# A change to a kernel

A Trainium2 kernel in raw Bass. Each change is traced through the code before it is run; then its result is given, and at the end why.

## The inputs

From the reference program:

~~~python
D_MODEL = 1024
BATCH = 1
SEQ = 512
DEPTH = 1
CHUNK = 64
RWKV_HEADS = 16
RWKV_HEAD_DIM = 64
RWKV_DIM = RWKV_HEADS * RWKV_HEAD_DIM
DECAY_LORA = 64
ICL_LORA = 64
GATE_LORA = 128
RWKV_COLS = 3 * RWKV_DIM + DECAY_LORA + ICL_LORA + GATE_LORA
RWKV_SPLITS = (RWKV_DIM, 2 * RWKV_DIM, 3 * RWKV_DIM, 3 * RWKV_DIM + DECAY_LORA, 3 * RWKV_DIM + DECAY_LORA + ICL_LORA)
GN_EPS = 64e-5
ATT_HQ = 16
ATT_HKV = 4
ATT_GROUP = ATT_HQ // ATT_HKV
ATT_DH = 64
WINDOW = 128
WINDOW_CHUNKS = WINDOW // CHUNK
Q_COLS = ATT_HQ * ATT_DH
KV_COLS = ATT_HKV * ATT_DH
QKV_COLS = Q_COLS + 2 * KV_COLS
N_BRANCH = 2
GATE_COLS = N_BRANCH * D_MODEL
IN_COLS = RWKV_COLS + QKV_COLS + GATE_COLS
D_FF = 2816
CONV_WIDTH = 3
RMS_EPS = 1e-6
NEG_INF = -1e30
kernel_name = 'hybrid_rwkv7_swa_sink_convffn'
_drawn_inputs = setup_inputs
def setup_inputs(seed: int = 0) -> dict:
    key = jax.random.key(seed)
    ks = jax.random.split(key, 32)
    f32 = jnp.float32
    L = DEPTH
    def nrm(k, shape, scale):
        return jax.random.normal(k, shape, f32) * scale
    return {
        'x': nrm(ks[0], (BATCH, SEQ, D_MODEL), 1.0),
        'norm1_g': 1.0 + nrm(ks[1], (L, D_MODEL), 0.05),
        'w_in': nrm(ks[2], (L, D_MODEL, IN_COLS), D_MODEL ** -0.5),
        'rwkv_mu': jax.random.uniform(ks[3], (L, RWKV_COLS), f32),
        'w0': jax.random.uniform(ks[4], (L, RWKV_DIM), f32, -6.0, 0.0),
        'w2': nrm(ks[5], (L, DECAY_LORA, RWKV_DIM), 0.1),
        'a0': nrm(ks[6], (L, RWKV_DIM), 0.5),
        'a2': nrm(ks[7], (L, ICL_LORA, RWKV_DIM), ICL_LORA ** -0.5),
        'g2': nrm(ks[8], (L, GATE_LORA, RWKV_DIM), GATE_LORA ** -0.5),
        'k_k': 0.85 + nrm(ks[9], (L, RWKV_DIM), 0.05),
        'k_a': 1.0 + nrm(ks[10], (L, RWKV_DIM), 0.05),
        'r_k': nrm(ks[11], (L, RWKV_HEADS, RWKV_HEAD_DIM), 0.1),
        'lnx_w': 1.0 + nrm(ks[12], (L, RWKV_DIM), 0.05),
        'lnx_b': nrm(ks[13], (L, RWKV_DIM), 0.02),
        'b_qkv': nrm(ks[14], (L, QKV_COLS), 0.02),
        'attn_sink': nrm(ks[15], (L, ATT_HQ), 1.0),
        'gate_b': nrm(ks[16], (L, GATE_COLS), 0.1),
        'w_proj_a': nrm(ks[17], (L, RWKV_DIM, D_MODEL), RWKV_DIM ** -0.5),
        'w_proj_b': nrm(ks[18], (L, Q_COLS, D_MODEL), Q_COLS ** -0.5),
        'w_out': nrm(ks[19], (L, D_MODEL, D_MODEL), D_MODEL ** -0.5),
        'norm2_g': 1.0 + nrm(ks[20], (L, D_MODEL), 0.05),
        'w_up': nrm(ks[21], (L, D_MODEL, 2 * D_FF), D_MODEL ** -0.5),
        'conv_w': nrm(ks[22], (L, CONV_WIDTH, 2 * D_FF), CONV_WIDTH ** -0.5),
        'conv_b': nrm(ks[23], (L, 2 * D_FF), 0.02),
        'w_down': nrm(ks[24], (L, D_FF, D_MODEL), D_FF ** -0.5),
        'normf_g': 1.0 + nrm(ks[25], (D_MODEL,), 0.05),
    }
def setup_inputs(seed=0):
    import zlib
    import numpy as np
    out = dict(_drawn_inputs(seed))
    spreads = {}
    factors = {'w2': 4.484,
     'k_k': 4.216,
     'k_a': 3.26,
     'lnx_w': 3.757,
     'lnx_b': 8.0,
     'b_qkv': 4.393,
     'attn_sink': 8.0,
     'gate_b': 4.425,
     'conv_b': 4.033}
    for name, (base, spread) in spreads.items():
        noise = np.random.default_rng([zlib.crc32(name.encode()), seed]).standard_normal(out[name].shape)
        drawn = base * np.exp(spread * noise) if base else spread * noise
        out[name] = __import__('jax').numpy.asarray(drawn.astype(out[name].dtype))
    for name, factor in factors.items():
        out[name] = (out[name] * factor).astype(out[name].dtype)
    return out
~~~

## The kernel

This version passes the check below. Parts that the changes do not touch are left out, as marked.

~~~python
from contextlib import ExitStack, contextmanager
import numpy as np
import concourse.bass as bass
from concourse import mybir
F32 = mybir.dt.float32
F32R = mybir.dt.float32r
F16 = mybir.dt.float16
U32 = mybir.dt.uint32
ALU = mybir.AluOpType
ACT = mybir.ActivationFunctionType
AX = mybir.AxisListType.X
P = 128
T = 512
D = 1024
KT = D // P
NT = T // P
C = 128
HD = 64
PAIRS = 8
DFF = 2816
FT = DFF // P
# ... lines 22 to 26 left out
RKV_TILES = 17
FILL_BANK = (7, 4, 7)
SCORE_BANK = (0, 1, 2, 3, 4, 5, 0, 1)
# ... lines 30 to 35 stand in the diff
FILL_V = N_GATE - N_FILL
N_DOWN = N_UP + 2 * FT
N_END = N_DOWN + FT
RESIDENT = FT - 4
LAST_COLS = (slice(0, 512), slice(512, 768), slice(768, 1024))
SEAM = 640
PARAMS, N_PAR = {}, 0
for _name, _n in (("g1", 8), ("gn2", 8), ("mu", 26), ("w0", 8), ("a0", 8), ("kk", 8), ("ka", 8),
                  ("rk", 8), ("lw", 8), ("lb", 8), ("bq", 12), ("bg", 16),
# ... lines 45 to 52 left out
        self.eng, self.sem, self.base, self.k = eng, sem, 0, 0
# ... lines 54 to 65 left out
def build(nc, x, norm1_g, w_in, rwkv_mu, w0, w2, a0, a2, g2, k_k, k_a, r_k, lnx_w, lnx_b,
          b_qkv, attn_sink, gate_b, w_proj_a, w_proj_b, w_out, norm2_g, w_up, conv_w,
          conv_b, w_down, normf_g, out):
    with ExitStack() as ctx:
        def sb(name, shape, dt=F32):
            return ctx.enter_context(nc.sbuf_tensor(name, shape, dt))
        def sem(name):
            return ctx.enter_context(nc.semaphore(name))
        ident = sb("ident", [P, P])
        ident16 = sb("ident16", [P, P], F16)
        headones = sb("headones", [P, P])
        headmean = sb("headmean", [P, P])
        meancols = sb("meancols", [P, P // NT])
        keycols = sb("keycols", [P, 2 * P // NT])
        krow = sb("krow", [P, P])
# ... lines 81 to 107 left out
        K = 1024
# ... lines 109 to 115 left out
            def take(name, shape, dt=F32):
                t = at(place[0], name, shape, dt)
                place[0] += size(shape, dt)
                assert place[0] <= end, name
                return t
            return take
        XHL, ZR, QR, KVR = 0, 32 * K, 80 * K, 96 * K
        WR = KVR + 2 * 2 * (T + AC) * 4
        xh = at(XHL, "xh", [P, KT, T], F32R)
        xl = at(XHL + 16 * K, "xl", [P, KT, T], F32R)
# ... lines 126 to 132 left out
        rows = at(QR + 4 * K, "rows", [P, 3, P])
        take = taker(WR, arena_bytes)
# ... lines 135 to 146 left out
        take = taker(PREP, arena_bytes)
# ... lines 148 to 152 left out
        bp = take("bp", [P, T])
        kp = take("kp", [P, T])
        shared = PREP + 20 * K + 32
# ... lines 156 to 162 stand in the diff
        take = taker(shared, shared + 10 * K)
        ysq = take("ysq", [P, T])
        q67 = at(shared + 2 * K, "q67", [P, 2, T])
        n1, v1, n2, yy = (take(name, [P, NT, 2, C], F16) for name in ("n1", "v1", "n2", "yy"))
        take = taker(QR, KVR)
# ... lines 168 to 172 left out
        zp = take("zp", [P, P])
# ... lines 174 to 185 stand in the diff
        ybl = at(ZR + 32 * K, "ybl", [P, KT, T], F32R)
# ... lines 187 to 206 left out
        whx = at(XHL + 16 * K, "whx", [P, 2, KT, P], F32R)
# ... lines 208 to 213 stand in the diff
        w_lo = sem("w_lo")
# ... lines 215 to 254 left out
        lora_ps = sem("lora_ps")
# ... lines 256 to 265 stand in the diff
        ops_ready = sem("ops_ready")
        kmod_ready = sem("kmod_ready")
        rk_product = sem("rk_product")
        rk_ready = sem("rk_ready")
# ... lines 270 to 297 left out
        var_ps = sem("var_ps")
        std_ready = sem("std_ready")
        std_ps = sem("std_ps")
        vex_ready = sem("vex_ready")
        rstd_ps = sem("rstd_ps")
        bonus_ps = sem("bonus_ps")
# ... lines 304 to 358 left out
        def _(sp):
            def load(n, b, pieces, reuse=True):
                if reuse:
                    sp.wait_ge(w_lo, n - 3)
                for dst, src in pieces:
                    sp.dma_start(dst, src).then_inc(loaded[b], 16)
# ... lines 365 to 377 left out
            for h in range(2):
                dst = rows[:, 0, h * HD:(h + 1) * HD]
                sp.dma_start(dst[o:o + 8], bqv[h]).then_inc(rows_in, 16)
                sp.dma_start(dst[o + 8:o + 10], bkv[0][h]).then_inc(rows_in, 16)
                sp.dma_start(dst[o + 10:o + 12], bkv[1][h]).then_inc(rows_in, 16)
# ... lines 383 to 415 left out
            with sp.Fori(0, FT // 2) as i:
                for u in range(4):
                    b = (2 + u) % RAW
                    src = w_up_v[:, :, (u % 2) * DFF:][:, :, bass.ts(i * 2 + u // 2, P)]
# ... lines 420 to 432 left out
        def _(pool):
# ... lines 434 to 447 left out
            for i in range(3):
                src = conv_w[0][i].rearrange("(n p) -> n p", p=P)
                dst = rows[(i % 2) * 44:(i % 2) * 44 + 44, 1 + i // 2, :]
                pool.dma_start(dst, src).then_inc(rows_in_pool, 16)
# ... lines 452 to 458 left out
            for b in range(2):
                for u in range(4):
                    g, ii = divmod(u, 2)
                    src = sv[b][g][ii:ii + 1].to_broadcast([HD, 2])
# ... lines 463 to 504 left out
            pool.dma_start(lora[0:HD, :], w2[0]).then_inc(misc_in, 16)
            pool.dma_start(lora[HD:P, :], a2[0]).then_inc(misc_in, 16)
            pool.dma_start(g2s[:, :], g2[0]).then_inc(misc_in, 16)
            def attention_out(c):
                pool.wait_ge(o_done, c + 1)
                cols = slice(c * AC, (c + 1) * AC)
                pool.dma_start(attn[:, :, cols], q[:, :, cols]).then_inc(q_stored, 16)
# ... lines 512 to 518 left out
            def bonus_product(n):
                pool.wait_ge(kmod_ready, n + 1)
                pool.wait_ge(ops_ready, n + 1)
                pool.tensor_tensor(z[:, n + 8, :], z[:, n, :], kmod[:, :], ALU.mult)\
                    .then_inc(rk_product, 1)
            def attention_back(i):
# ... lines 525 to 528 left out
                dst = qb[:, 2 * i:2 * i + 2, :] if i < 3 else q67[:, :, :]
                pool.dma_start(dst, attn[:, 2 * i:2 * i + 2, :]).then_inc(q_back[i], 16)
            for c in range(6):
                attention_out(c)
            pool.wait_ge(scores_ps, 16)
            pool.wait_ge(vwin_in, 8)
            chain(pool.memset(gb[:, :, :, :], 0.0))
            own = gb[:, :, :, 0:C].rearrange("p j h t -> p (j h) t")
# ... lines 537 to 549 stand in the diff
                    for i in range(3):
                        attention_back(i)
# ... lines 552 to 558 stand in the diff
            attention_back(3)
            for u in range(2):
# ... lines 561 to 582 left out
        def _(act):
            chain = Chain(act, act_chain)
            def split(n, b, hb, first=False):
# ... lines 586 to 588 left out
                act.activation(flat(whi[:, hb]), flat(raw[:, b]), ACT.Copy).then_inc(w_hi, 1)
            def split_down(u):
                n = N_DOWN + u
                dst = whx if u in (RESIDENT, RESIDENT + 1) else whi
# ... lines 593 to 605 left out
            for j in range(NT):
                if j == 2:
                    act.wait_ge(par_t, 1)
                    act.activation(par[:, 0:KT], ps[7][:, 0:KT], ACT.Copy).then_inc(g1_ready, 1)
# ... lines 610 to 612 left out
                if j:
                    lo = 0 if j == 1 else j
                    act.activation(stat[:, 4 + lo:5 + j], stat[:, lo:j + 1], ACT.Sqrt,
                                   scale=1.0 / D, bias=eps_col[:, 0:1]).then_inc(x_sq, 1)
            split(0, 0, 0, first=True)
            act.wait_ge(g1_ready, 1)
            for k in range(KT):
                act.wait_ge(x_t, k + 1)
                act.activation(xh[:, k, :], ps[k][:, :], ACT.Copy,
                               scale=col["g1"][:, k:k + 1]).then_inc(xh_ready, 1)
            split(1, 1, 1, first=True)
            act.wait_ge(par_t, 2)
            act.activation(par[:, KT:N_PAR], ps[7][:, KT:N_PAR], ACT.Copy).then_inc(par_ready, 1)
# ... lines 626 to 639 left out
            def biased(dst, n, bank, func, bias):
                act.wait_ge(slot_done, n + 1)
                act.activation(dst, ps[bank][:, :], func, bias=bias).then_inc(ps_free, 1)
# ... lines 643 to 650 left out
            def window(c):
                act.activation(qc[:, :, :], q[:, :, bass.ds(c * AC, AC)], ACT.Copy,
                               scale=HD ** -0.5).then_inc(win_in, 1)
# ... lines 654 to 656 left out
            def values_back(c):
                act.wait_ge(vtok_ps, c + 1)
                act.activation(vtok[:, :, :, :],
                               ps[4][:, 0:2 * P].rearrange("p (g h v) -> p g h v", g=2, h=2),
                               ACT.Copy).then_inc(vtok_ready, 1)
# ... lines 662 to 667 left out
            def pcol(name, n):
                o = PARAMS[name][0] + n
                return par[:, o:o + 1]
            def key_square(n):
                act.activation(ksq[:, n, :], z[:, n + 8, :], ACT.Square, scale=pcol("kk", n))\
                    .then_inc(sq_ready, 1)
# ... lines 674 to 682 stand in the diff
                               bias=whalf[:, n:n + 1]).then_inc(tanh_ready, 1)
            def rate_tanh(n, bank=5):
                act.wait_ge(lora_ps, n * 2 + 2)
                act.activation(t1[:, :], ps[bank][:, :], ACT.Tanh, scale=0.5,
                               bias=ahalf[:, n:n + 1]).then_inc(tanh_ready, 1)
            def exponentials_of(n):
# ... lines 689 to 691 left out
                act.activation(e[:, :, 0:1], cum[:, :, C // 2 - 1:C // 2], ACT.Exp, scale=-1.0)
                act.activation(em[:, :].unsqueeze(2), cum[:, :, C // 2 - 1:C // 2], ACT.Exp)
                act.activation(ei[:, :], t0[:, :], ACT.Exp, scale=-1.0).then_inc(exps_ready, 1)
                table(ACT.Sqrt)
            def norm_square(d):
                act.wait_ge(out_ps, 2 * d + 2)
                act.activation(ysq[:, :], ps[6][:, :], ACT.Square).then_inc(ysq_ready, 1)
                act.activation(ysb[:, :], ps[6][:, :], ACT.Copy, scale=pcol("lw", d))\
# ... lines 700 to 705 stand in the diff
            def fill_out(t):
                n, bank = N_FILL + t, FILL_BANK[t % 3]
                if t < FILL_V:
                    keep(z[:, RKV_TILES + t, :], n, bank, RKV_TILES + t)
# ... lines 710 to 714 left out
            def weights(n):
                split(n, n % RAW, n % HL)
            def token_copies(n):
# ... lines 718 to 720 left out
                act.activation(flat(btok), ps[3][:, :], ACT.Copy).then_inc(tok_ready, 1)
                act.wait_ge(tok_ps, n * 3 + 3)
                act.activation(flat(ktok), ps[1][:, :], ACT.Copy).then_inc(tok_ready, 1)
            def score_copy(n):
                act.wait_ge(g_ready, n * 8 + 4)
                act.activation(n1[:, :, :, :], gb[:, :, :, 0:C], ACT.Copy).then_inc(n1_ready, 1)
            def hi_part(dst, src, i):
                act.activation(flat(dst[:, 2 * i:2 * i + 2]), flat(src[:, 2 * i:2 * i + 2]),
                               ACT.Copy).then_inc(yh_ready, 1)
            def group(t, g):
                return t[:, 2 * g:2 * g + 2].rearrange("p j h t -> p (j h t)")
            def invert(n, d, following):
                def transposed(lv):
                    for g in range(2):
                        act.wait_ge(x_ps, n * (2 * LEVELS - 2) + (2 * lv + g - 1))
                        dst = high_half(group(xx, g), lv)
                        src = high_half(ps[2 * g + 1][:, :], lv)
                        act.activation(dst, src, ACT.Copy).then_inc(x_ready, 1)
                for lv in range(LEVELS):
                    if lv:
# ... lines 741 to 755 stand in the diff
                            decay_tanh(n + 1)
                transposed(LEVELS - 1)
                for g in range(2):
                    act.wait_ge(r_ps, n * 2 + g + 1)
                    act.activation(v1[:, 2 * g:2 * g + 2].rearrange("p j h t -> p (j h t)"),
                                   ps[2 * g][:, :], ACT.Copy).then_inc(r_ready, 1)
                if following:
                    rate_tanh(n + 1)
                    exponentials_of(n + 1)
            def rkv(t):
                n = N_RKV + t
                if t < RKV_TILES - 1:
                    weights(n + 2)
# ... lines 769 to 784 left out
            for t in range(RKV_TILES):
# ... lines 786 to 807 left out
                if t == RKV_TILES - 2:
                    act.wait_ge(consts, 3)
                    key_norm()
                    table(ACT.Tanh)
# ... lines 812 to 818 stand in the diff
            token_copies(0)
            invert(0, None, True)
            for n in range(1, PAIRS):
                following = n < PAIRS - 1
                weights(N_FILL + 3 * n)
                if not following:
# ... lines 825 to 831 left out
                weights(N_FILL + 3 * n + 1)
                token_copies(n)
                invert(n, n - 1, following)
            weights(N_PROJ + 1)
# ... lines 836 to 842 stand in the diff
            norm_square(PAIRS - 1)
# ... lines 844 to 846 left out
            weights(N_PROJ + 2)
            act.wait_ge(pair_done, PAIRS)
            act.activation(yah[:, 7, :], z[:, 7, :], ACT.Copy).then_inc(yh_ready, 1)
            def projections(i, first=False):
                for u in range(4):
# ... lines 852 to 858 left out
                    if u % 2:
                        act.wait_ge(mix_ready, m + 1)
                        act.activation(mh[:, bass.ds(m, 1), :], ta[:, u // 2, :].unsqueeze(1),
                                       ACT.Copy).then_inc(mh_ready, 1)
            def x1_turned(m):
                act.wait_ge(x1_t, m + 1)
                act.activation(x1[:, m, :], ps[4 + m % 2][:, :], ACT.Copy).then_inc(x1t_ready, 1)
# ... lines 866 to 868 left out
            for i in range(2):
                for u in range(4):
# ... lines 871 to 881 left out
                    act.activation(xnh[:, m, :], x1[:, m, :], ACT.Copy,
                                   scale=col["gn2"][:, m:m + 1]).then_inc(xnh_ready, 1)
# ... lines 884 to 889 left out
            act.activation(rs1[:, :], ps[3][:, :], ACT.Copy).then_inc(rs_ready, 1)
            for m in (KT - 2, KT - 1):
                x1_turned(m)
            with act.Fori(0, FT // 2) as i:
                for u in range(4):
# ... lines 895 to 898 left out
                    act.activation(c[:, :], sq1[:, u % 2, :], ACT.Identity,
                                   scale=par[:, bass.ds(j + (PARAMS["cw2"][0] + half), 1)],
# ... lines 901 to 930 left out
            act.activation(flat(ot)[:, SEAM:D], flat(ot)[:, SEAM:D], ACT.Copy,
                           scale=stat[:, 7 + NT:8 + NT]).then_inc(out_ready[1], 1)
        @block.vector
        def _(dve):
# ... lines 935 to 939 left out
            def lo_part(dst, src, hi, s, k):
                dve.tensor_tensor(dst, src, hi.bitcast(F32), ALU.subtract).then_inc(s, k)
            for i, (lo, hi) in enumerate(((0, 2), (2, 3), (3, 4))):
                dve.wait_ge(x_sq, i + 1)
                dve.reciprocal(stat[:, 8 + lo:8 + hi], stat[:, 4 + lo:4 + hi]).then_inc(x_inv, 1)
# ... lines 945 to 974 left out
            def maxima(c):
                mask = notfirst[:, bass.ds(c * AC, P)].unsqueeze(1).to_broadcast([P, 4, P])
                dve.wait_ge(scores_ps, 2 * c + 2)
                for half in range(2):
                    last = dve.tensor_tensor(sc[:, half:8:2, :],
# ... lines 980 to 994 left out
            def pcol(name, n):
                o = PARAMS[name][0] + n
                return par[:, o:o + 1]
            def tile(n):
                return z[:, n, :]
            def chunks(t):
                return t.rearrange("p (j t) -> p j t", t=C)
            def decays(n):
# ... lines 1003 to 1006 left out
                dve.tensor_tensor(chunks(t0[:, :]), chunks(wcum[:, :]),
                                  chunks(wcum[:, :])[:, :, C // 2 - 1:C // 2].to_broadcast(
                                      [P, NT, C]), ALU.subtract).then_inc(rel_ready, 1)
            def prepare(n):
# ... lines 1011 to 1017 stand in the diff
                    dve.wait_ge(tanh_ready, n * 2 + 2)
                    chain(dve.tensor_scalar(t1[:, :], t1[:, :], 0.5, 0.5, ALU.mult, ALU.add))
                def factor():
                    chain(dve.tensor_scalar(t2[:, :], t1[:, :], 1.0, pcol("ka", n), ALU.subtract,
# ... lines 1022 to 1042 left out
            def value_tokens(n):
# ... lines 1044 to 1046 left out
                chain(dve.tensor_reduce(vsum[:, :], ps[2][:, :].rearrange("p (u v) -> p u v", v=HD), AX,
                                        ALU.add))
                dve.scalar_tensor_tensor(vp[:, :, :].rearrange("p j (h v) -> p (j h) v", v=HD),
                                         vsum[:, :].unsqueeze(2).to_broadcast([P, 2 * NT, HD]),
                                         -1.0 / HD,
                                         ps[2][:, :].rearrange("p (u v) -> p u v", v=HD), ALU.mult,
                                         ALU.add).then_inc(vp_ready, 1)
            def spread(dst, src):
                return dve.tensor_copy(dst[:, :].rearrange("p (u v) -> p u v", v=HD),
                                       src[:, :].unsqueeze(2).to_broadcast([P, 2 * NT, HD]))
# ... lines 1057 to 1070 stand in the diff
                spread(ysq, ystd).then_inc(vex_ready, 1)
            def masked(n, f):
                j0, h = (f % 4) // 2 * 2, f % 2
                dst = (gb, gk)[f // 4][:, j0:j0 + 2, h, :]
# ... lines 1075 to 1078 left out
                dve.copy_predicated(dst, causal[:, :].bitcast(U32).unsqueeze(1)
                                    .to_broadcast([P, 2, 2 * C]),
# ... lines 1081 to 1089 stand in the diff
                chain(dve.tensor_tensor(ysb[:, :], ysb[:, :], ps[6][:, :], ALU.mult))
            def with_bonus(d):
                product = tile(d + 8) if d < PAIRS - 1 else bp[:, :]
                chain(dve.scalar_tensor_tensor(ysb[:, :], ysb[:, :], pcol("lb", d), product,
                                               ALU.add, ALU.add))
# ... lines 1095 to 1098 left out
            def weights(n):
                split(n, n % RAW, n % HL)
            def weights_half(n, half):
                ks = slice(half * KT // 2, (half + 1) * KT // 2)
                if half == 0:
                    dve.wait_ge(w_hi, n + 1)
                last = dve.tensor_tensor(flat(wlo[:, n % HL, ks]), flat(raw[:, n % RAW, ks]),
                                         flat(whi[:, n % HL, ks]).bitcast(F32), ALU.subtract)
                if half:
                    last.then_inc(w_lo, 1)
# ... lines 1109 to 1111 left out
            def invert(n, d, following):
                dve.wait_ge(rk_product, n + 1)
# ... lines 1114 to 1118 left out
                for lv in range(LEVELS):
                    for g in range(2):
# ... lines 1121 to 1129 left out
                        mask = low_half(level_mask[:, lv, :], lv).unsqueeze(1)\
                            .to_broadcast([P, 4, n_b, m])
# ... lines 1132 to 1141 left out
                                .then_inc(y_ready[g], 1)
# ... lines 1143 to 1158 stand in the diff
                if following:
# ... lines 1160 to 1187 left out
            def y_lo(t, i, order):
                dst, src, hi = ((yal, z, yah), (ybl, qb, ybh))[t]
# ... lines 1190 to 1203 left out
            for t in range(RKV_TILES):
# ... lines 1205 to 1215 left out
                        .then_inc(o_done, 1)
# ... lines 1217 to 1223 stand in the diff
            n = N_RKV + RKV_TILES - 1
            for piece in prep[:6]:
                piece()
            shift(z[:, RKV_TILES - 1, :], n, (RKV_TILES - 1) % 2, RKV_TILES - 1)
            for piece in prep[6:]:
                piece()
            weights(n + 2)
# ... lines 1231 to 1234 left out
            for n in range(1, PAIRS):
# ... lines 1236 to 1239 left out
                weights(N_FILL + 3 * n)
                fill_low(3 * n - 1)
                for f in range(6):
                    masked(n, f)
# ... lines 1244 to 1250 stand in the diff
                dve.wait_ge(yh_ready, order + 1)
                lo_part(dst, src, hi, yl_ready, 1)
            scan(PAIRS - 1, {("first",): [lambda: weights(N_PROJ + 1)],
                             (0, "u"): [lambda: add_bonus(PAIRS - 1)],
# ... lines 1255 to 1318 left out
            with chain.loop(FT // 2, 4) as i:
                for u in range(4):
                    n, j = i * 4 + N_UP + u, i * 2 + u // 2
                    c, src, half = (cg, cv)[u % 2], sq1[:, u % 2, :], (u % 2) * FT
# ... lines 1323 to 1357 left out
            def inverse(j):
                dve.wait_ge(y_rms, j + 1)
                dve.reciprocal(stat[:, 8 + j:9 + j], stat[:, 4 + j:5 + j]).then_inc(y_inv, 1)
# ... lines 1361 to 1394 left out
        def _(pe):
# ... lines 1396 to 1433 left out
            def product(n, hb, bank, hi, lo, kn=KT, first=True, last=True, tile_n=None, ready=None):
                pe.wait_ge(w_lo, n + 1)
                if first and tile_n is not None:
                    pe.wait_ge(ps_free, tile_n - 1)
                for k in range(kn):
                    if ready:
                        ready(k)
                    pe.matmul(ps[bank][:, :], whi[:, hb, k, :], hi(k), start=first and k == 0,
                              stop=False)
                    pe.matmul(ps[bank][:, :], whi[:, hb, k, :], lo(k), start=False, stop=False)
                    ins = pe.matmul(ps[bank][:, :], wlo[:, hb, k, :], hi(k), start=False,
                                    stop=last and k == kn - 1)
                ins.then_inc(slot_done, 1)
            pe.wait_ge(consts, 1)
            pe.wait_ge(g1_in, 16)
            pe.transpose(ps[7][:, 0:KT], rows[0:KT, 0, :], ident[0:KT, 0:KT]).then_inc(par_t, 1)
# ... lines 1450 to 1459 left out
            def xs(t):
                return lambda k: t[:, k, :]
            product(0, 0, 0, xs(xh), xs(xl), ready=lambda k: pe.wait_ge(xl_ready, k + 1))
# ... lines 1463 to 1484 left out
            def values(c):
                pe.wait_ge(vwin_in, c + 1)
                for g in range(2):
                    ins = pe.transpose(ps[4][:, g * P:(g + 1) * P], vc[:, g, :], ident[:, :])
# ... lines 1489 to 1491 left out
            for u in range(4):
                if u == 3:
                    attention_scores(0)
                product(N_QKV + 8 + u, u % 2, u % 2, xs(xh), xs(xl), tile_n=N_QKV + 8 + u)
            L2 = 2 * LEVELS - 2
            def small_products(n, banks=(6, 5)):
                cols = slice(n * P, (n + 1) * P)
                for h in range(2):
# ... lines 1500 to 1510 stand in the diff
                    ins = pe.transpose(ps[bank][:, j * P:(j + 1) * P], src[:, j * P:(j + 1) * P],
                                       ident[:, :])
                return ins
            def key_sums():
                pe.wait_ge(sq_ready, PAIRS)
                for n in range(PAIRS):
                    o = 2 * PAIRS * 2 - 2 - 2 * n
                    for j in range(NT):
                        r = j * (P // NT)
                        ins = pe.matmul(ps[2][r:r + P // NT, 0:C], keycols[:, o:o + P // NT],
# ... lines 1521 to 1532 stand in the diff
            def bonus(d, bank=5):
                pe.wait_ge(rk_product, d + 1)
                pe.wait_ge(rk_ready, d + 1)
                pe.matmul(ps[bank][:, :], rkones[:, :], z[:, d + 8, :], start=True, stop=True)\
                    .then_inc(bonus_ps, 1)
            def gate(d, bank=5):
                pe.matmul(ps[bank][:, :], g2s[:, d * P:(d + 1) * P], lora_g_in[:, :], start=True,
                          stop=True).then_inc(gmul_ps, 1)
# ... lines 1541 to 1547 stand in the diff
            def scores(n, d, fill):
                pe.wait_ge(ops_ready, n + 1)
                if n == 0:
                    pe.wait_ge(ps_free, N_FILL)
                for f in range(0, 8, 2):
                    src, j0 = (bp, kp)[f // 4], f % 4
                    if f == 6:
                        pe.wait_ge(g_ready, n * 8 + 2)
                    for j in range(j0, j0 + 2):
                        for h in range(2):
                            hs = slice(h * HD, (h + 1) * HD)
                            ins = pe.matmul(ps[SCORE_BANK[f + h]][:, (j - j0) * 2 * C:
                                                                  (j - j0 + 1) * 2 * C],
                                            src[hs, j * C:(j + 1) * C], ar[hs, 1 - n % 2, j, :],
# ... lines 1562 to 1564 left out
                if d is not None:
                    norm_var(d)
                fill("scores")
                if d is not None:
                    turned_var(d)
                pe.wait_ge(g_ready, n * 8 + 3)
                turned(2, z[:, n + 16, :]).then_inc(tok_ps, 1)
                pe.wait_ge(g_ready, n * 8 + 4)
                turned(3, bp).then_inc(tok_ps, 1)
                if d is not None:
                    deviations(d)
# ... lines 1576 to 1583 stand in the diff
                        pe.wait_ge(y_start, n * 2 + g + 1)
                    else:
# ... lines 1586 to 1592 left out
                    return ins
                pe.wait_ge(n1_ready, n + 1)
# ... lines 1595 to 1602 stand in the diff
                        if lv == 0:
                            if g == 1:
# ... lines 1605 to 1635 left out
                                            start=True, stop=True)
                        ins.then_inc(y_ps, 1)
# ... lines 1638 to 1644 stand in the diff
                for g in range(2):
# ... lines 1646 to 1653 left out
                pe.wait_ge(ps_free, N_FILL + 3 * n + 2)
                for h in range(2):
                    hs = slice(h * HD, (h + 1) * HD)
# ... lines 1657 to 1668 left out
            def scan(d, fill):
# ... lines 1670 to 1684 left out
                for j in range(NT):
# ... lines 1686 to 1696 left out
                    if j < NT - 1:
                        if j:
                            pe.matmul(sb_, ident[:, :], stm[:, j % 2, :], start=True, stop=False)
# ... lines 1700 to 1711 left out
                    else:
# ... lines 1713 to 1720 stand in the diff
            FILL_FIRST = {"scores": 1, "centred": 1, "tokens": 1, (0, "masks"): 1, (1, "masks"): 1,
                          (1, "update"): 1, (2, "update"): 1, (3, "masks"): 1, (4, "masks"): 1,
                          (4, "update"): 1, (5, "masks"): 1, (5, "update"): 1, (6, "masks"): 1,
                          (6, "update"): 1, "remainder": 1, "inverse": 2}
            SCAN_FIRST = {(1, "state"): 1}
            FILL_LAST = {"tokens": 1, (0, "masks"): 2, (1, "masks"): 1, (1, "update"): 1,
                         (2, "masks"): 1, (2, "update"): 1, (3, "masks"): 1, (4, "masks"): 2,
                         (4, "update"): 1, (5, "masks"): 1, (5, "update"): 1, (6, "masks"): 1,
                         (6, "update"): 1, "remainder": 1, "inverse": 2}
            class Filler:
                def __init__(self):
                    self.t = -1
                    self.following()
                def following(self):
# ... lines 1735 to 1754 left out
            for t in range(RKV_TILES):
# ... lines 1756 to 1767 left out
                if t - 1 in CHUNK_TILE:
# ... lines 1769 to 1772 left out
                    for u in range(8):
# ... lines 1774 to 1777 left out
                        hs = slice(half * HD, (half + 1) * HD)
# ... lines 1779 to 1784 left out
                if t == RKV_TILES - 2:
                    pe.wait_ge(consts, 3)
                    pe.wait_ge(misc_in, 16 * 11)
# ... lines 1788 to 1805 stand in the diff
                invert(n, n - 1, n < PAIRS - 1, by(FILL if n < PAIRS - 1 else FILL_LAST))
            assert filler.t == 23 and tb.m == 12
            pe.wait_ge(xf_ready, 2 * PAIRS)
            bonus(PAIRS - 1, 2)
# ... lines 1810 to 1918 left out
def kernel(**inputs):
# ... lines 1920 to 1923 left out
    for name in _INS:
        a = np.ascontiguousarray(inputs[name])
        arrays[f"in_{name}"] = a
        args.append(nc.dram_tensor(f"in_{name}", a.shape, mybir.dt.from_np(a.dtype),
                                   kind="ExternalInput").ap())
# ... lines 1929 to 1931 left out
~~~

## The check

Each version is built for the chip and then run in the instruction-level simulator with its race detector on. The run must end, and the outputs must be finite and agree with the reference within bounds. A version can fail by a data race, a semaphore race, a deadlock, NaN or inf, wrong values, a read of memory that it has not written, or a refusal by the build. The simulator fills memory that was never written with NaN and refuses most reads of bytes that still belong to an earlier tile.

## Change 1, to the kernel above

~~~diff
--- before.py
+++ after.py
@@ -30,6 +30,7 @@
 WARM = 24
 HALF_EXP = float(-0.5 * np.exp(-0.5))
 NEG = -1e30
+KEY0 = 2 * PAIRS * 2 - 2
 RAW, HL = 4, 2
 N_AUX, N_QKV, N_RKV, N_GATE, N_PROJ, N_OUT, N_UP = 0, 2, 14, 38, 54, 70, 78
 N_FILL = N_RKV + RKV_TILES
@@ -156,7 +157,6 @@
         assert shared >= PREP + 4 * (3 * T + NT * (C + 1) + 4 * NT * C + 2 * T)
         take = taker(shared, arena_bytes)
         kqn, kkn, kmod, t1, ei = (take(name, [P, T]) for name in ("kqn", "kkn", "kmod", "t1", "ei"))
-        knorm = take("knorm", [P, NT, 2 * PAIRS])
         ystd = take("ystd", [P, 2 * NT])
         em = take("em", [P, NT])
         carry = take("carry", [P, 2, NT])
@@ -174,12 +174,14 @@
         yrow = take("yrow", [P, P])
         stm = take("stm", [P, 2, P])
         rkones = take("rkones", [P, P])
+        brow = take("brow", [P, P])
         take = taker(KVR, PREP)
         gb = take("gb", [P, NT, 2, 2 * C])
         gst = take("gst", [P, 2, T])
         xx = take("xx", [P, NT, 2, C], F16)
         ysb = take("ysb", [P, T])
         gk = take("gk", [P, NT, 2, 2 * C])
+        rkcols = take("rkcols", [P, P // NT])
         yah = at(XHL, "yah", [P, KT, T], F32R)
         yal = at(XHL + 16 * K, "yal", [P, KT, T], F32R)
         ybh = at(ZR + 16 * K, "ybh", [P, KT, T], F32R)
@@ -208,6 +210,8 @@
         wlx = at(XHL + 24 * K, "wlx", [P, 2, KT, P], F32R)
         gates = nc.dram_tensor("gates_scratch", (16, P, T), F32, kind="Internal").ap()
         attn = nc.dram_tensor("attn_scratch", (P, KT, T), F32, kind="Internal").ap()
+        key_rows = nc.dram_tensor("key_scratch", (P, P), F32, kind="Internal").ap()
+        bonus_rows = nc.dram_tensor("bonus_scratch", (P, P), F32, kind="Internal").ap()
         ps = [ctx.enter_context(nc.psum_tensor(f"ps{b}", [P, T], F32)) for b in range(8)]
         loaded = [sem(f"loaded{b}") for b in range(RAW)]
         w_hi = sem("w_hi")
@@ -256,10 +260,11 @@
         sq_ready = sem("sq_ready")
         ss_ps = sem("ss_ps")
         norm_ready = sem("norm_ready")
-        norm_ps = sem("norm_ps")
-        kex_ready = sem("kex_ready")
-        kn_ps = sem("kn_ps")
-        kqn_ready = sem("kqn_ready")
+        krow_ready = sem("krow_ready")
+        krow_stored = sem("krow_stored")
+        kqn_in = sem("kqn_in")
+        brow_stored = sem("brow_stored")
+        bonus_in = sem("bonus_in")
         tanh_ready = sem("tanh_ready")
         rel_ready = sem("rel_ready")
         exps_ready = sem("exps_ready")
@@ -537,13 +542,32 @@
             pool.affine_select(out=own, in_=own, compare_op=ALU.not_equal, fill=-1.0, base=0,
                                pattern=[[0, 2 * NT], [-1, C]], channel_multiplier=1)\
                 .then_inc(cleared, 1)
-            for c in (6, 7):
-                attention_out(c)
+            def by_head(rows, c):
+                return rows.rearrange("(j c) t -> c j t", j=NT)[c:c + 1].to_broadcast([HD, NT, P])
+            def key_norms_in(n):
+                for h in range(2):
+                    pool.dma_start(kqn[h * HD:(h + 1) * HD, :].rearrange("p (j t) -> p j t", j=NT),
+                                   by_head(key_rows, 2 * n + h)).then_inc(kqn_in, 16)
+            def bonus_back(d):
+                pool.wait_ge(std_ready, d + 1)
+                pool.dma_start(bonus_rows, brow[:, :]).then_inc(brow_stored, 16)
+                pool.wait_ge(brow_stored, 16 * (d + 1))
+                for h in range(2):
+                    pool.dma_start(z[h * HD:(h + 1) * HD, d + 8, :]
+                                   .rearrange("p (j t) -> p j t", j=NT),
+                                   by_head(bonus_rows, h)).then_inc(bonus_in, 16)
+            attention_out(6)
+            pool.wait_ge(krow_ready, 1)
+            pool.dma_start(key_rows, krow[:, :]).then_inc(krow_stored, 16)
+            pool.wait_ge(krow_stored, 16)
+            key_norms_in(0)
+            attention_out(7)
             pool.wait_ge(ops_ready, 1)
             pool.memset(gk[:, :, :, :], 0.0).then_inc(cleared, 1)
             bonus_product(0)
             pool.wait_ge(q_stored, 16 * 8)
             pool.memset(zp[:, :], 0.0).then_inc(cleared, 1)
+            key_norms_in(1)
             remainder(0)
             for n in range(1, PAIRS):
                 if n == PAIRS - 1:
@@ -552,7 +576,11 @@
                 bonus_product(n)
                 if 3 * n - 1 >= FILL_V:
                     gate_out(3 * n - 1 - FILL_V)
+                bonus_back(n - 1)
                 remainder(n)
+                if n < PAIRS - 1:
+                    pool.wait_ge(var_ps, n)
+                    key_norms_in(n + 1)
                 for t in (3 * n, 3 * n + 1):
                     if t >= FILL_V:
                         gate_out(t - FILL_V)
@@ -674,9 +702,6 @@
             def key_norm():
                 act.wait_ge(ss_ps, 1)
                 act.activation(krow[:, :], ps[2][:, 0:P], ACT.Sqrt).then_inc(norm_ready, 1)
-            def key_norm_back(n, bank=6):
-                act.wait_ge(kn_ps, n + 1)
-                act.activation(kqn[:, :], ps[bank][:, :], ACT.Copy).then_inc(kqn_ready, 1)
             def decay_tanh(n, bank=6):
                 act.wait_ge(lora_ps, n * 2 + 1)
                 act.activation(t0[:, :], ps[bank][:, :], ACT.Tanh, scale=0.5,
@@ -700,6 +725,8 @@
                     .then_inc(y_scaled, 1)
             def deviation(d):
                 act.wait_ge(var_ps, d + 1)
+                if d < PAIRS - 1:
+                    act.activation(brow[:, :], ps[6][:, P:2 * P], ACT.Copy)
                 act.activation(yrow[:, :], ps[6][:, 0:P], ACT.Sqrt, bias=eps_col[:, 1:2])\
                     .then_inc(std_ready, 1)
             og = PARAMS["bg"][0]
@@ -741,15 +768,15 @@
                         if lv > 1:
                             transposed(lv - 1)
                     if lv == 2:
-                        act.activation(rkones[:, :], headones[:, :], ACT.Copy, scale=pcol("rk", n))\
+                        dst, src = (rkcols, keycols[:, KEY0:KEY0 + P // NT]) if following else \
+                            (rkones, headones[:, :])
+                        act.activation(dst[:, :], src, ACT.Copy, scale=pcol("rk", n))\
                             .then_inc(rk_ready, 1)
                     if lv == 2 and following:
                         table(ACT.Tanh)
                     if lv == 3:
                         fill_out(3 * n)
                         weights(N_FILL + 3 * n + 2)
-                    if lv == 5 and following:
-                        key_norm_back(n + 1)
                     if lv == 6:
                         fill_out(3 * n + 1)
                         if following:
@@ -812,7 +839,6 @@
                     decay_tanh(0, 3)
                     rate_tanh(0, 4)
                 if t == RKV_TILES - 1:
-                    key_norm_back(0, 2)
                     exponentials_of(0)
                 rkv(t)
             score_copy(0)
@@ -836,7 +862,7 @@
             for i in range(3):
                 hi_part(yah, z, i)
             act.wait_ge(q_back[3], 16)
-            act.wait_ge(bonus_ps, PAIRS)
+            act.wait_ge(bonus_ps, 1)
             act.wait_ge(pair_done, PAIRS - 1)
             act.activation(flat(ybh[:, 6:8]), flat(q67), ACT.Copy).then_inc(yh_ready, 1)
             act.activation(yah[:, 6, :], z[:, 6, :], ACT.Copy).then_inc(yh_ready, 1)
@@ -1011,7 +1037,7 @@
                 r_p, k_p = tile(n), tile(n + 8)
                 par2 = n % 2
                 def key():
-                    dve.wait_ge(kqn_ready, n + 1)
+                    dve.wait_ge(kqn_in, 32 * (n + 1))
                     dve.scalar_tensor_tensor(kkn[:, :], k_p, pcol("kk", n), kqn[:, :], ALU.mult,
                                              ALU.mult)
                 def rates():
@@ -1057,14 +1083,9 @@
             def by_token(t):
                 return t.rearrange("p (j h) -> p j h", j=NT)[:, :, 0:2]
             def key_factors():
-                dve.wait_ge(norm_ps, 1)
-                sums = ps[2][:, P:2 * P].rearrange("p (j h) -> p j h", j=NT)[:, :, 0:2 * PAIRS]
-                chain(dve.tensor_scalar(knorm[:, :, :], sums, 1e-12, None, ALU.max))
-                chain(dve.reciprocal(knorm[:, :, :], knorm[:, :, :]))
-            def key_norms(n):
-                dve.tensor_copy(kqn[:, :].rearrange("p (j h v) -> p j h v", j=NT, h=2),
-                                knorm[:, :, 2 * n:2 * n + 2].unsqueeze(3)
-                                .to_broadcast([P, NT, 2, HD])).then_inc(kex_ready, 1)
+                dve.wait_ge(norm_ready, 1)
+                chain(dve.tensor_scalar(krow[:, :], krow[:, :], 1e-12, None, ALU.max))
+                dve.reciprocal(krow[:, :], krow[:, :]).then_inc(krow_ready, 1)
             def deviations(d):
                 dve.wait_ge(std_ps, d + 1)
                 chain(dve.reciprocal(by_token(ystd[:, :]), by_token(ps[6][:, P:2 * P])))
@@ -1081,9 +1102,12 @@
                                     ps[SCORE_BANK[f]][:, :].rearrange("p (j t) -> p j t", j=2))\
                     .then_inc(g_ready, 1)
             def add_bonus(d):
-                dve.wait_ge(bonus_ps, d + 1)
-                dst, bank = (tile(d + 8), 5) if d < PAIRS - 1 else (bp[:, :], 2)
-                chain(dve.tensor_tensor(dst, tile(d + 16), ps[bank][:, :], ALU.mult))
+                if d < PAIRS - 1:
+                    dve.wait_ge(bonus_in, 32 * (d + 1))
+                    chain(dve.tensor_tensor(tile(d + 8), tile(d + 16), tile(d + 8), ALU.mult))
+                else:
+                    dve.wait_ge(bonus_ps, 1)
+                    chain(dve.tensor_tensor(bp[:, :], tile(d + 16), ps[2][:, :], ALU.mult))
             def scaled_output(d):
                 dve.wait_ge(rstd_ps, d + 1)
                 dve.wait_ge(y_scaled, d + 1)
@@ -1143,16 +1167,19 @@
                     if lv in (1, 2) and d is not None:
                         weights_half(N_FILL + 3 * n + 1, lv - 1)
                     if lv == 2 and d is not None:
-                        add_bonus(d)
-                    if lv == 3 and d is not None:
-                        with_bonus(d)
+                        scaled_output(d)
                     if lv == 3:
-                        if following:
-                            key_norms(n + 1)
+                        if d is not None:
+                            add_bonus(d)
                         fill_low(3 * n)
                     if lv == 4:
-                        weights(N_FILL + 3 * n + 2)
+                        if d is None:
+                            weights(N_FILL + 2)
+                        else:
+                            with_bonus(d)
+                            weights_half(N_FILL + 3 * n + 2, 0)
                     if lv == 5 and d is not None:
+                        weights_half(N_FILL + 3 * n + 2, 1)
                         gated(d)
                     if lv == 6:
                         fill_low(3 * n + 1)
@@ -1217,7 +1244,6 @@
                 if t == RKV_TILES - 2:
                     dve.wait_ge(consts, 3)
                     key_factors()
-                    key_norms(0)
                     decays(0)
                 if t < RKV_TILES - 1:
                     rkv(t)
@@ -1244,7 +1270,6 @@
                 deviations(n - 1)
                 for f in range(6, 8):
                     masked(n, f)
-                scaled_output(n - 1)
                 value_tokens(n)
                 invert(n, n - 1, n < PAIRS - 1)
             def y_lo_of(dst, src, hi, order):
@@ -1500,11 +1525,11 @@
                     hs = slice(h * HD, (h + 1) * HD)
                     pe.matmul(ps[banks[h]][:, :], lora[hs, cols], lora_in[hs, :], start=True,
                               stop=True).then_inc(lora_ps, 1)
-            def by_row(bank, src, sums):
+            def by_row(bank, src, sums, o=0):
                 for j in range(NT):
                     r = j * (P // NT)
-                    ins = pe.matmul(ps[bank][r:r + P // NT, 0:C], sums, src[:, j * C:(j + 1) * C],
-                                    start=True, stop=True)
+                    ins = pe.matmul(ps[bank][r:r + P // NT, o:o + C], sums,
+                                    src[:, j * C:(j + 1) * C], start=True, stop=True)
                 return ins
             def turned(bank, src):
                 for j in range(NT):
@@ -1521,12 +1546,6 @@
                                         ksq[:, n, j * C:(j + 1) * C], start=n == 0,
                                         stop=n == PAIRS - 1)
                 ins.then_inc(ss_ps, 1)
-            def turned_sums():
-                pe.wait_ge(norm_ready, 1)
-                pe.transpose(ps[2][:, P:2 * P], krow[:, :], ident[:, :]).then_inc(norm_ps, 1)
-            def key_norms(n, bank=6):
-                pe.wait_ge(kex_ready, n + 1)
-                turned(bank, kqn).then_inc(kn_ps, 1)
             def deviations(d):
                 pe.wait_ge(vex_ready, d + 1)
                 turned(6, ysq).then_inc(rstd_ps, 1)
@@ -1541,7 +1560,12 @@
             def norm_var(d):
                 pe.wait_ge(ysq_ready, d + 1)
                 pe.wait_ge(y_scaled, d + 1)
-                by_row(6, ysq, meancols[:, :]).then_inc(var_ps, 1)
+                last = by_row(6, ysq, meancols[:, :])
+                if d < PAIRS - 1:
+                    pe.wait_ge(rk_product, d + 1)
+                    pe.wait_ge(rk_ready, d + 1)
+                    last = by_row(6, z[:, d + 8, :], rkcols[:, :], P)
+                last.then_inc(var_ps, 1)
             def turned_var(d):
                 pe.wait_ge(std_ready, d + 1)
                 pe.transpose(ps[6][:, P:2 * P], yrow[:, :], ident[:, :]).then_inc(std_ps, 1)
@@ -1576,8 +1600,6 @@
                 fill("centred")
                 pe.wait_ge(g_ready, n * 8 + 8)
                 turned(1, kp).then_inc(tok_ps, 1)
-                if d is not None:
-                    bonus(d)
             def invert(n, d, following, fill):
                 def y_written(g, lv):
                     if lv == 1:
@@ -1595,8 +1617,6 @@
                 for lv in range(LEVELS):
                     if lv == 4 and d is not None:
                         gate(d)
-                    if lv == 5 and following:
-                        key_norms(n + 1)
                     if lv == 0:
                         fill("tokens")
                     for g in range(2):
@@ -1638,7 +1658,6 @@
                     if lv == 6 and following:
                         if d is not None:
                             pe.wait_ge(pair_done, n)
-                        pe.wait_ge(kqn_ready, n + 2)
                         small_products(n + 1)
                     fill((lv, "update"))
                 pe.wait_ge(n2_ready, n + 1)
@@ -1713,8 +1732,8 @@
                         output(j, "vsu")
             SLOT_A = {"scores": 1, "centred": 1, "tokens": 1, (0, "masks"): 2, (1, "masks"): 1,
                       (1, "update"): 1, (2, "masks"): 1}
-            SLOT_C = {(2, "update"): 1, (3, "masks"): 1, (4, "masks"): 2, (5, "masks"): 2,
-                      (5, "update"): 1, (6, "masks"): 1}
+            SLOT_C = {(2, "update"): 1, (3, "masks"): 1, (4, "masks"): 1, (4, "update"): 1,
+                      (5, "masks"): 2, (5, "update"): 1, (6, "masks"): 1}
             SLOT_B = {"remainder": 2, "inverse": 2, (1, "state"): 1, (2, "state"): 1,
                       (3, "state"): 1, "output": 1}
             FILL = {**SLOT_A, **SLOT_C, **SLOT_B}
@@ -1788,18 +1807,13 @@
                     pe.wait_ge(vtok_ready, 8)
                     key_sums()
                     small_products(0, (3, 4))
-                if t == RKV_TILES - 1:
-                    key_norms(0, 2)
-                product(n, t % 2, t % 2, xs(xh), xs(xl), tile_n=n,
-                        ready=(lambda k: turned_sums() if k == 4 else None)
-                        if t == RKV_TILES - 2 else None)
+                product(n, t % 2, t % 2, xs(xh), xs(xl), tile_n=n)
             pe.wait_ge(o_done, 8)
             filler(6)
             scores(0, None, by(FILL_FIRST))
             invert(0, None, True, by(FILL_FIRST))
             for n in range(1, PAIRS):
                 pe.wait_ge(xf_ready, n * 2)
-                pe.wait_ge(kqn_ready, n + 1)
                 pe.wait_ge(tanh_ready, n * 2 + 2)
                 scan(n - 1, by(FILL if n > 1 else SCAN_FIRST))
                 scores(n, n - 1, by(FILL))
~~~

### Trace

1. Hunks in order.
- `KEY0 = 30` is added; `knorm` is removed; `brow` [128,128] and `rkcols` [128,32] are added in SBUF.
- DRAM scratch `key_rows` and `bonus_rows` is added.
- Semaphores `norm_ps`, `kex_ready`, `kn_ps`, `kqn_ready` become `krow_ready`, `krow_stored`, `kqn_in`, `brow_stored`, `bonus_in`.
- Pool: `key_norms_in`, `bonus_back`, and reordering of `attention_out(6)`, `attention_out(7)`; the loop gets `bonus_back(n - 1)` and a `var_ps` wait followed by `key_norms_in(n + 1)`.
- ACT: `key_norm_back` is removed, `deviation` copies `ps[6]` columns 128:256 to `brow`, and `rkcols` replaces `rkones` while `following`; `bonus_ps` counts to 1.
- DVE: `key()` waits `kqn_in`; `key_factors` works on `krow`; `add_bonus`, `scaled_output`, `with_bonus` and the weight halves move.
- PE: `by_row` takes a column offset, `norm_var` adds the bonus sums, `turned_sums`, `key_norms` and `bonus(d)` in `scores` go; one fill slot moves.

2. Key rows, first trip. ACT writes `krow` with `norm_ready`; DVE waits `norm_ready` 1, clamps at 1e-12, takes the reciprocal and increments `krow_ready`. Pool waits for it, stores `krow`, waits `krow_stored` 16, then issues two loads, each adding 16 to `kqn_in`. `key()` for n=0 waits 32. For n it waits 32(n+1), all loads issued so far, so no partial count can satisfy it provided that loads of n+1 are not issued before those of n have been consumed. `key_norms_in(1)` follows `ops_ready >= 1`, and later ones follow `bonus_product(n)` with `ops_ready >= n + 1`; preparation n has by then waited on its own loads. The count closes.

3. Are the rows the right ones? `key_sums` uses `o = 30 - 2n`, so head columns land on row 32j + 2n + h. `by_head(key_rows, 2n + h)` selects row 2n + h of each group of 32 and broadcasts over 64 partitions with the shape [64,4,128]; `kqn` viewed as `p j t` has the same shape. Rows without a head hold sqrt of zero, clamped, so the reciprocal is about 1e12 and finite. Shapes and values close.

4. Bonus. `KEY0` is 30, the offset for n=0, so the slice 30:62 is 32 wide and gives rows 32j + h, matching `by_head(bonus_rows, h)`. `rkcols` scaled by `rk` for pair d is written at lv 2 of inversion d, before `rk_ready` d+1, which `norm_var(d)` awaits together with `rk_product` d+1. Pair 7 still uses `rkones` and `bonus(7, 2)`, the only increment left on `bonus_ps`; both waits are now 1. Closed.

5. PSUM bank 6. `by_row` writes columns 0:128 and then 128:256; only the last matmul increments `var_ps`. The Trainium skill on TensorE states that matmuls complete in program order, so the count covers both. A second start clears bits but not data, and the first sums are already complete. ACT reads both ranges before `std_ready`; `turned_var` writes 128:256 only after `std_ready`. Closed.

6. `brow`: ACT copies it, then the Sqrt increments `std_ready`; that queue is strict FIFO, and Pool waits `std_ready` d+1. The store is awaited before the loads. The loads overwrite `z[:, d + 8, :]`, read by PE before `var_ps`, hence before `std_ready`. DVE waits `bonus_in` 32(d+1) before multiplying. Closed.

7. Deadlock on Pool: trip n waits `ops_ready` n+1, then `std_ready` n, both produced up to the start of scores n, before PE needs `n2_ready` n+1. For n=1: `var_ps` 1 arrives after `norm_var(0)`, which needs `rk_product` 1 and `rk_ready` 1, both already issued in pair 0. No cycle is visible.

8. Where does `kqn` lie? The first taker of `shared` starts with `kqn`, so its bytes are shared+0 to shared+2048. The later line `take = taker(shared, shared + 10 * K)` followed by `ysq = take("ysq", [P, T])` starts at the same offset. `kqn` and `ysq` are the same 2 KiB per partition. Is `ysq` dead when `key_norms_in(n + 1)` writes?

9. Uses of `ysq` for d = n-1: ACT `norm_square` writes it; PE `norm_var` reads it and increments `var_ps`; DVE `deviations(d)` then runs `spread(ysq, ystd)`, writing it again, with `vex_ready`; PE `deviations(d)` waits `vex_ready` d+1 and runs `turned(6, ysq)`, incrementing `rstd_ps`. The last use ends at `rstd_ps` n, not at `var_ps` n.

10. Trip n=1 on Pool: `bonus_back(0)` waits `std_ready` 1; `remainder(1)`; `pool.wait_ge(var_ps, n)` with n=1; `key_norms_in(2)` starts. `std_ready` 1 is produced by ACT after `var_ps` 1, so the new wait adds nothing. Meanwhile PE must still do `turned_var(0)`, DVE the reciprocal and spread, PE the second transpose. The DMA writes of `kqn` overlap the spread's write and the transpose's read of the same bytes.

11. Could something order them? The removed code wrote `kqn` on DVE at lv 3, after `scaled_output(n - 1)` waited `rstd_ps` n. The new code has no such wait on Pool. `brow_stored` is Pool's own DMA. The body of `remainder` is left out, so its waits are not visible. `n2`, which PE awaits through `n2_ready`, suggests it needs `n1_ready`; ACT's `score_copy` gives that after `g_ready` 8n+4. DVE issues `masked` 0 to 5 before `deviations(n - 1)`, so `g_ready` 8n+4 precedes the spread and would not order it. No printed line on Pool reaches `rstd_ps` or `vex_ready`.

12. Same question for the middle trip n=3: `var_ps` 3 against `rstd_ps` 3, same gap. Trip n=6 loads pair 7 under the same gap; n=7 loads nothing. At the other end, `norm_square(n)` rewrites `ysq` after `out_ps` 2n+2, a separate question that the left-out scan lines decide.

13. Remaining: the fill slot moves from `(4, "masks")` 2 to 1 plus `(4, "update")` 1, with an unchanged sum. `weights_half` for slot 3n+2 issues both halves, the second incrementing `w_lo`, so the counts hold.

14. Forecast: everything closes except the load into `kqn`, which shares bytes with `ysq` while DVE and PE still use them between `var_ps` n and `rstd_ps` n. The race detector should meet this in pair 1, before any wrong value is compared. The only reservation is a wait hidden in `remainder`.

Verdict before the run: it fails with a data race (chance of passing: 12 in 100).

### Result

The version failed with a data race.

~~~text
RaceCondition: Single-core race (core 0)
WRITE(kqn_77) without proper synchronization with prior op READ(ysq_85) which is PE instruction #1410, but this WRITE is only synchronized with PE instructions through #1397. The current op is SDMA packets on SWDGE queue 0 (qPoolDynamic) engines 0,1,2,3,4,5,6,7,8,9,10,11,12,13,14,15 (#35 on engine 0).
Prior Instruction I-6027 :  PE Matmult wait:S[vex_ready]>=1 out=[dt.float32@ps6_set:[[512, 128], [1, 128]]] in=[dt.float32@ident_set:[[128, 128], [1, 128]], dt.float32@ysq_85_set:[[512, 128], [1, 128]]] start_tensor_calc=True stop_tensor_calc=True is_transpose=True tile_size=(128, 128) tile_position=(0, 0) 
Current Instruction I-922 :  PL DMACopy wait:S[var_ps]>=1 out=[dt.float32@kqn_77_set:[[512, 64], [128, 4], [1, 128]]] in=[dt.float32@key_scratch_set+512:[[0, 64], [4096, 4], [1, 128]]] queue=qPoolDynamic mode=Copy oob_is_err=True cce_op=AluOpType.bypass single_packet=False ant_dge_precooked=False  update:S[kqn_in]+=16
~~~

## Trying a fix

Steps 8 to 11 found this fault. `WRITE(kqn_77)` is `key_norms_in(2)` in trip 1, released by `S[var_ps]>=1` (PE through #1397). `READ(ysq_85)`, PE #1410, is a transpose of `turned(6, ysq)`. Pool must wait for `rstd_ps` n.

~~~diff
--- before.py
+++ after.py
@@ -580,5 +580,5 @@
                 remainder(n)
                 if n < PAIRS - 1:
-                    pool.wait_ge(var_ps, n)
+                    pool.wait_ge(rstd_ps, n)
                     key_norms_in(n + 1)
                 for t in (3 * n, 3 * n + 1):
~~~

The increment of `rstd_ps` sits on the last transpose of `ysq`, and that transpose waits for the spread through `vex_ready`, so both uses precede the load. PE reaches `rstd_ps` n inside scores n, before it needs the next keys, so no cycle is visible. What remains is a left-out wait in `remainder`, or the order between `key()` and the next `norm_square`, which the removed `kqn_ready` waits may have carried. Chance of passing: 77 in 100.

The patched version passed the check.

The pass confirms that waiting for `rstd_ps` n orders the loads of `kqn` in trips 1 to 6 after the uses of `ysq` for pair n-1. The patch cures the fault, and the change otherwise stays whole. It gives up the overlap of those loads with the spread and the second transposes. The pass does not show what waits `remainder` holds, and the patched version was not run on a chip.

## Why change 1 failed

The deciding rule is that a write must be ordered after every earlier use of the bytes it shares, here up to the last transpose's read of `ysq`; it comes from the code's overlap and the message. Before the change, `scaled_output(n - 1)` waited for that read on DVE, the engine that then wrote `kqn` at lv 3.

A chip is exposed too: the Trainium skill's architecture page calls unsynchronised concurrent access to the same memory a real hazard. The overlap could corrupt either the key norms or the deviations (not run).

The trace in hindsight. Steps 8 to 11 decided it. One detail of step 7 is false: `std_ready` n is not produced by the start of scores n, because `norm_var(n - 1)` stands after the score matmuls inside `scores`. It still comes before `invert`, so the step's conclusion holds. Recounted: source offset 512 in `key_scratch` is row 4, hence the load for pair 2 in trip n=1.

Step 11 left open whether `remainder` waits for the transpose; the message settles that nothing there did. Step 12 left open `norm_square(n)` rewriting `ysq`; the pass of the patched version shows no race there in the simulator. Step 7's account of `n2_ready` also leaned on left-out lines. The message does not name DVE's spread; that it was unordered too is likely.

To carry over. When a buffer's writer moves to another engine or queue, list every tile whose bytes overlap the buffer, and make the new writer wait on something that is ordered after the last earlier read or write of those bytes; a semaphore raised before that use is not enough.
